# A change to a kernel

A Trainium2 kernel in raw Bass. Each change is traced through the code before it is run; then its result is given, and at the end why.

## The inputs

From the reference program:

~~~python
D_MODEL = 1024
BATCH = 1
SEQ = 1024
DEPTH = 1
DEC_BATCH = 8
DEC_SEQ = 16
PAST_LEN = 256
CHUNK = 64
HEAD_DIM = 64
ATTN_SCALE = HEAD_DIM ** -0.5
NEG_INF = -1e30
EPS = 1e-6
A_HEADS = 8
A_WIDTH = A_HEADS * HEAD_DIM
A_BACK_CHUNKS = 8
A_PAST = A_BACK_CHUNKS * CHUNK
A_BAND = (A_BACK_CHUNKS + 1) * CHUNK
REL_CLIP = 256
REL_SIZE = (CHUNK - 1) + REL_CLIP + 1
B_HEADS = 8
B_KV_HEADS = 2
B_GROUP = B_HEADS // B_KV_HEADS
B_WIDTH = B_HEADS * HEAD_DIM
B_KV_WIDTH = B_KV_HEADS * HEAD_DIM
B_WINDOW = 128
B_BACK_CHUNKS = B_WINDOW // CHUNK
B_PAST = B_BACK_CHUNKS * CHUNK
B_BAND = (B_BACK_CHUNKS + 1) * CHUNK
MIX_WIDTH = A_WIDTH + B_WIDTH
IN_WIDTH = 3 * A_WIDTH + B_WIDTH + 2 * B_KV_WIDTH
PEER_HEADS = 8
N_KEYS = 128
N_EXPERTS = N_KEYS * N_KEYS
PEER_TOPK = 16
D_KEY = 256
D_HALF = D_KEY // 2
PEER_BLOCK = 128
kernel_name = "hymba_chunk_band_swa_peer_stream_step"
_drawn_inputs = setup_inputs
def setup_inputs(seed: int = 0) -> dict:
    key = jax.random.key(seed)
    ks = jax.random.split(key, 20)
    f32 = jnp.float32
    la = min(A_PAST, PAST_LEN)
    lb = min(B_WINDOW, PAST_LEN)
    def nrm(k, shape, scale):
        return jax.random.normal(k, shape, f32) * scale
    return {
        "x_prompt": nrm(ks[0], (BATCH, SEQ, D_MODEL), 1.0),
        "x_sample": nrm(ks[1], (DEC_BATCH, DEC_SEQ, D_MODEL), 1.0),
        "cache_a_k": nrm(ks[2], (DEPTH, DEC_BATCH, la, A_HEADS, HEAD_DIM), 1.0),
        "cache_a_v": nrm(ks[3], (DEPTH, DEC_BATCH, la, A_HEADS, HEAD_DIM), 1.0),
        "cache_b_k": nrm(ks[4], (DEPTH, DEC_BATCH, lb, B_KV_HEADS, HEAD_DIM), 1.0),
        "cache_b_v": nrm(ks[5], (DEPTH, DEC_BATCH, lb, B_KV_HEADS, HEAD_DIM), 1.0),
        "norm1_g": 1.0 + nrm(ks[6], (DEPTH, D_MODEL), 0.02),
        "w_in": nrm(ks[7], (DEPTH, D_MODEL, IN_WIDTH), D_MODEL ** -0.5),
        "rel_bias": nrm(ks[8], (DEPTH, A_HEADS, REL_SIZE), 0.1),
        "sinks": nrm(ks[9], (DEPTH, B_HEADS), 0.5),
        "out_norm_a_g": 1.0 + nrm(ks[10], (DEPTH, A_WIDTH), 0.02),
        "out_norm_b_g": 1.0 + nrm(ks[11], (DEPTH, B_WIDTH), 0.02),
        "w_out": nrm(ks[12], (DEPTH, MIX_WIDTH, D_MODEL), MIX_WIDTH ** -0.5),
        "norm2_g": 1.0 + nrm(ks[13], (DEPTH, D_MODEL), 0.02),
        "w_query": nrm(ks[14], (DEPTH, D_MODEL, PEER_HEADS * D_KEY), D_MODEL ** -0.5),
        "sub_keys": nrm(ks[15], (DEPTH, PEER_HEADS, 2, N_KEYS, D_HALF), D_HALF ** -0.5),
        "expert_u": nrm(ks[16], (DEPTH, N_EXPERTS, D_MODEL), D_MODEL ** -0.5),
        "expert_v": nrm(ks[17], (DEPTH, N_EXPERTS, D_MODEL), PEER_HEADS ** -0.5),
        "norm_f_g": 1.0 + nrm(ks[18], (D_MODEL,), 0.02),
    }
def setup_inputs(seed=0):
    import zlib
    import numpy as np
    out = dict(_drawn_inputs(seed))
    spreads = {}
    factors = {'out_norm_a_g': 9.629, 'out_norm_b_g': 9.61, 'norm2_g': 8.95, 'norm_f_g': 8.414}
    for name, (base, spread) in spreads.items():
        noise = np.random.default_rng([zlib.crc32(name.encode()), seed]).standard_normal(out[name].shape)
        drawn = base * np.exp(spread * noise) if base else spread * noise
        out[name] = __import__('jax').numpy.asarray(drawn.astype(out[name].dtype))
    for name, factor in factors.items():
        out[name] = (out[name] * factor).astype(out[name].dtype)
    return out
~~~

## The kernel

This version passes the check below. Parts that the changes do not touch are left out, as marked.

~~~python
import concourse.bass as bass
from concourse import mybir
from concourse.alu_op_type import AluOpType as ALU
from contextlib import ExitStack
F32 = mybir.dt.float32
U32 = mybir.dt.uint32
BF16 = mybir.dt.bfloat16
ACT = mybir.ActivationFunctionType
AX_X = mybir.AxisListType.X
P = 128
D = 1024
KD = D // P
HD = 64
H = 8
AW = H * HD
NT_PROMPT = 8
NT = 9
W_IN = 3 * AW + AW + 4 * HD
A_BLK = 5
A_KEYS = A_BLK * P
B_KEYS = 2 * P
STREAMS = 8
FR = 16
# ... lines 24 to 54 left out
select_length = sum(STEP_LENGTH[s[0]] for s in SELECTION)
before = 0
# ... lines 57 to 65 left out
for s in SELECTION:
    slot = 0
    while spent >= sum(FIRST_SHARE[:slot + 1]) and slot < 7:
        slot += 1
    FIRST_AT.setdefault(slot, []).append(s)
    spent += STEP_LENGTH[s[0]]
ARENA = 56000
# ... lines 73 to 80 stand in the diff
S_KEYS = S_B.stop
class Chain:
    def __init__(self, eng, sem):
        self.eng, self.sem, self.n = eng, sem, 0
# ... lines 85 to 91 left out
    def pass_on(self):
        self.eng.sem_inc(self.sem, 1)
# ... lines 94 to 97 left out
def invert_rms(dve, ch, r, squares, tmp, width):
    v, q = tmp[:, 0, :], tmp[:, 1, :]
    ch.mark(dve.tensor_scalar(v, squares, 1.0 / width, EPS, ALU.mult, ALU.add))
    ch.mark(dve.reciprocal(r, r))
    ch.settle()
    ch.mark(dve.tensor_tensor(q, r, r, ALU.mult))
    ch.settle()
    ch.mark(dve.tensor_tensor(q, q, v, ALU.mult))
    ch.settle()
    ch.mark(dve.tensor_scalar(q, q, -0.5, 1.5, ALU.mult, ALU.add))
    ch.settle()
# ... lines 109 to 115 stand in the diff
    ctx = ExitStack()
    with ctx:
        def sem(name):
            return ctx.enter_context(nc.semaphore(name))
        PS = ctx.enter_context(nc.psum_tensor("PS", [P, 8, 512], F32))
# ... lines 121 to 137 left out
        w_in_sb = carve(KD, W_IN)
        w_query_sb = arena_t[:, 0:KD * 2048].rearrange("p (a b) -> p a b", a=KD)
        subk_sb = arena_t[:, KD * 2048:KD * 2048 + 16 * P].rearrange("p (a b) -> p a b", a=16)
        shared_top = top[0]
        RING_AT = shared_top
        w_out_sb = carve(KD, D)
# ... lines 144 to 165 left out
        oT = carve(KD, P)
        qT = carve(KD * P + FR)
# ... lines 168 to 170 left out
        g1_sb = carve(KD)
        g_ab_sb = carve(KD)
# ... lines 173 to 175 left out
        rstd = carve(3)
# ... lines 177 to 184 left out
        v_0, vb_0, vb_1 = carve(AW), carve(P), carve(P)
        top[0] += 3
        ROWS_AT = top[0]
        x_sb = [carve(D), carve(D), x_2]
        z = carve(Z_IN)
        xT = carve(KD, P)
        sc = [carve(A_KEYS) for _ in range(4)]
        xn = carve(KD, P)
        v_ring = [v_0] + [carve(AW) for _ in range(V_RING - 1)]
        vb_ring = [vb_0, vb_1, carve(P)]
        xn_flat = xn.rearrange("p a b -> p (a b)")
        PT, OA, OB, OB_SAMPLE, SSQ, UNIT = 4, 6, 2, 7, 5, 7
# ... lines 197 to 203 stand in the diff
        pool_chain = sem("pool_chain")
# ... lines 205 to 212 stand in the diff
        kv_stored = sem("kv_stored")
        qkT_psum = sem("qkT_psum")
        qT_ready = sem("qT_ready")
# ... lines 216 to 311 left out
        ACC, Q_BANK, K_BANK = 0, 6, 7
# ... lines 313 to 348 left out
        def xb(n):
            b = 2 + 2 * (n % 2)
            return PS[:, b:b + 2, :].rearrange("p a b -> p (a b)")
# ... lines 352 to 363 stand in the diff
                sp.dma_start(sink_sb[:, 0:H], sinks[0:1, :].broadcast_to([P, H])).then_inc(const_in, 16)
                sp.dma_start(sink_sb[:, H:H + 2], sink_rows).then_inc(const_in, 16)
                sp.dma_start(bias_a_sb, bias_a).then_inc(const_in, 16)
                sp.dma_start(bias_b_sb, bias_b).then_inc(const_in, 16)
                sp.dma_start(w_out_sb, w_out.rearrange("(k p) n -> p k n", p=P)).then_inc(w_out_in, 16)
                def store_kv(t):
                    sp.wait_ge(z_ready, 5 * t + 5)
                    sample = t == NT_PROMPT
                    rows = slice(0, P) if sample else slice((t - 4) * P, (t - 3) * P)
                    sp.dma_start((ak_s if sample else ak_p)[rows, :], z[:, AW:2 * AW]).then_inc(kv_stored, 16)
                    sp.dma_start((av_s if sample else av_p)[rows, :], v_ring[t % V_RING]).then_inc(kv_stored, 16)
                    if t >= NT_PROMPT - 1:
                        sp.dma_start(bk_s if sample else bk_p, z[:, 3 * AW:Z_IN]).then_inc(kv_stored, 16)
                        sp.dma_start(bv_s if sample else bv_p, vb_ring[t % VB_RING]).then_inc(kv_stored, 16)
                def store_h(t):
                    sp.wait_ge(h_ready, 4 * t + 4)
                    sp.dma_start(h_dram[t * P:(t + 1) * P, :], x_sb[t % 3]).then_inc(h_stored, 16)
                    sp.wait_ge(h_stored, 16 * t + 16)
                def load_keys(b):
                    q = cache_k_in[b % 2]
                    sp.dma_start(ckT_sb[b % 2].rearrange("p a b -> p (a b)"), ckT[b * P:(b + 1) * P, :]).then_inc(q, 16)
                    sp.dma_start(ckbT_sb[b % 2], ckbT[b * P:(b + 1) * P, :]).then_inc(q, 16)
                def load_values(b):
                    q, fr = cache_v_in[b % 2], slice(b * FR, (b + 1) * FR)
                    sp.dma_start(cv_sb[b % 2], cv[b * CA:(b + 1) * CA, :].rearrange("(a p) c -> p a c", p=P)).then_inc(q, 16)
                    sp.dma_start(cvb_sb[b % 2], cvb[b * P:(b + 1) * P, :]).then_inc(q, 16)
# ... lines 390 to 402 left out
                for t in range(NT_PROMPT):
                    if t >= 4:
                        store_kv(t)
                    if t >= 1:
                        store_h(t - 1)
# ... lines 408 to 413 stand in the diff
                sp.dma_start(bias_s_sb, bias_s).then_inc(bias_s_in, 16)
                load_keys(0)
# ... lines 416 to 419 left out
                sp.wait_ge(qkT_psum, 4 * NT)
                sp.dma_start(g2_bc, g2[0:1, :].broadcast_to([P, D])).then_inc(g2_in, 16)
# ... lines 422 to 431 left out
                sp.dma_start(gf_bc, gf[0:1, :].broadcast_to([P, D])).then_inc(gf_in, 16)
                for t in range(NT):
                    if t + 1 < NT:
                        spread(t + 1)
                    if t >= 1:
                        store(t - 1)
                        if t + 2 < NT:
# ... lines 439 to 441 left out
                store(NT - 1)
                sp.wait_ge(y_stored, 16 * NT)
            @block.gpsimd
            def _(pool):
# ... lines 446 to 448 left out
                pool.memset(eps, EPS).then_inc(ident_ready, 1)
                pool.wait_ge(ident_ready, 1)
# ... lines 451 to 456 stand in the diff
                pool.wait_ge(masks, 2)
                pool.wait_ge(const_in, 16 * 5)
                pool.memset(bias_a_sb[0:64, :, A_KEYS - 64:A_KEYS], NEG).then_inc(masks, 1)
# ... lines 460 to 465 stand in the diff
                pool.dma_start(subk_sb.rearrange("p a b -> p (a b)"), subk).then_inc(w_query_ready, 16)
                pool.wait_ge(kv_stored, 16 * 14)
# ... lines 468 to 476 left out
                for c in range(3):
                    if c:
                        pool.wait_ge(pick_ready, c)
                    rows = slice(32 * c, 32 * c + 32)
                    pool.affine_select(out=pick[rows, :], in_=pick[rows, :], compare_op=ALU.not_equal, fill=1.0,
                                       base=0, pattern=[[-1, 32]], channel_multiplier=1).then_inc(pick_ready, 1)
                pool.wait_ge(pick_ready, 3)
                for t in range(NT):
                    pool.wait_ge(routed, t + 1)
                    for o in range(SLOTS):
# ... lines 487 to 489 left out
                        if n == 0:
                            pool.wait_ge(do_psum, STREAMS)
                            pool.wait_ge(ssq_psum, NT)
                        if n == RING - FIRST_BLOCK:
                            pool.wait_ge(wo_psum, 4 * NT)
# ... lines 495 to 501 left out
            def _(act):
                def norm(t):
# ... lines 504 to 531 stand in the diff
                        act.mul(qT[:, 4 * P * half:4 * P * (half + 1)], PS[:, bank, :], SCALE).then_inc(qT_ready, 1)
                def exps(t, m):
                    w = width(t, m)
# ... lines 535 to 542 left out
                def evacuate(t, m):
                    w = min(width(t, m), 4 * P)
                    for h in range(2):
                        act.wait_ge(pT_psum, 16 * t + 2 * m + h + 1)
                        act.wait_ge(o_psum, 8 * t + m)
                        act.copy(pT[:, h, 0:w // P, :].rearrange("p a b -> p (a b)"), PS[:, PT + h, 0:w]).then_inc(pT_ready, 1)
                def evacuate_own(t, m):
                    act.wait_ge(own_psum, owns(8 * t + m))
                    act.copy(pT[:, :, A_BLK - 1, :], PS[:, PT, 0:2 * P].rearrange("p (a b) -> p a b", a=2))\
                       .then_inc(own_ready, 1)
# ... lines 553 to 559 stand in the diff
                        act.wait_ge(wo_psum, 4 * t)
                    half = slice(4 * g, 4 * g + 4)
                    act.copy(oT[:, half, :].rearrange("p a b -> p (a b)"), PS[:, bank, :]).then_inc(oT_ready, 1)
                    act.wait_ge(oT_ready, 2 * t + g + 1)
                    squares_of = xn if t < NT_PROMPT else sq_s
                    act.activation(squares_of[:, half, :], oT[:, half, :], ACT.Square).then_inc(sq_ready, 1)
                def out_rms(t):
                    act.wait_ge(sso_ready, t + 1)
                    act.activation(rstd[:, 1:3], ss[:, 1:3], ACT.Sqrt, bias=eps, scale=1.0 / AW).then_inc(rmso_ready, 1)
                def stream(b):
                    for r in range(2):
                        s = sc_s[2 * (b % 2) + r]
                        for g, cols in enumerate((S_A, S_B)):
                            c = 4 * (b % 2) + 2 * g + r
                            act.wait_ge(dnm_ready, b + 1)
                            act.activation(s[:, cols], s[:, cols], ACT.Exp, bias=nm[:, c:c + 1],
# ... lines 576 to 579 left out
                def stream_turned(b):
                    for r in range(2):
# ... lines 582 to 584 left out
                        act.copy(pT[:, r, 0:3, :].rearrange("p a b -> p (a b)"), PS[:, PT + r, 0:3 * P]).then_inc(dpT_ready, 1)
                        act.copy(pT[0:48, r, 3, :], PS[0:48, PT + r, 3 * P:4 * P]).then_inc(dpT_ready, 1)
                def route(t, step, k=0):
                    p = t % 2
                    queries_in, keys_in = (Q_FIRST, K_FIRST) if t == 0 else (Q_BANK, K_BANK)
                    if step == "norm":
                        act.wait_ge(h_in[t % 3], 16 * (t // 3) + 16)
                        if t == 0:
                            act.wait_ge(kv_stored, 16 * 14)
                            act.wait_ge(qkT_psum, 4 * NT)
# ... lines 595 to 604 left out
                    if step == "q":
                        act.wait_ge(q_psum, 4 * t + k + 1)
                        act.copy(qT2.rearrange("p a b -> p (a b)"), PS[:, queries_in, :]).then_inc(q_ready, 1)
                    if step == "keys":
# ... lines 609 to 613 left out
                        at = 4 * (k % 2)
                        act.copy(s_sb[:, at:at + 4, :].rearrange("p a b -> p (a b)"), PS[:, keys_in, :])\
# ... lines 616 to 619 left out
                    if step == "turned":
                        act.wait_ge(turn_psum, 2 * t + 2)
                        act.copy(gate_T[p], PS[:, keys_in, 0:P]).then_inc(gate_T_ready, 1)
                        act.wait_ge(gate_T_ready, t + 1)
                def squares(t):
                    act.wait_ge(acc_free, t + 1)
                    act.wait_ge(split_ready, 3 * min(t + 3, NT))
                    act.wait_ge(x2T_psum, min(t + 3, NT))
                    act.activation(x2, hb[t % 3], ACT.Square, accum_out=ss2[:, 1:2]).then_inc(ssf_ready, 1)
                    act.wait_ge(ssf_ready, t + 1)
                    act.activation(rstd2[:, 1:2], ss2[:, 1:2], ACT.Sqrt, bias=eps, scale=1.0 / D)\
# ... lines 631 to 633 left out
                for k in PIECES:
                    piece(0, k)
                queries(0)
                norm(1)
                for t in range(NT_PROMPT):
                    exps(t, 0)
                    for m in range(8):
                        if m < 7:
# ... lines 642 to 650 stand in the diff
                    queries(t + 1)
                    out_rms(t)
                    if t + 2 < NT:
# ... lines 654 to 672 left out
                for t in range(NT):
                    for f in range(FOURS):
                        if t + 1 < NT:
# ... lines 676 to 685 left out
                        for g in range(4):
                            tok = 32 * g + f
                            act.activation(wz[n % 2][:, g, 31:32], a_gelu[n % 2][:, g:g + 1], ACT.Copy,
                                           scale=gate_T[t % 2][:, tok:tok + 1]).then_inc(wgt_ready, 1)
                squares(NT - 1)
            @block.vector
            def _(dve):
# ... lines 693 to 706 stand in the diff
                    dve.wait_ge(qkT_psum, 4 * t + 2)
                    dve.tensor_copy(k_to, PS[:, 1, :].rearrange("p (a b) -> p a b", a=4)).then_inc(kT_ready, 1)
                    dve.wait_ge(qkT_psum, 4 * t + 4)
                    dve.tensor_copy(kb_all[:, slot] if t < NT_PROMPT else kb_new, PS[:, SSQ, 0:P]).then_inc(kT_ready, 1)
                def out_rms(t):
# ... lines 712 to 714 left out
                    invert_rms(dve, ch, rstd[:, 1:3], ss[:, 1:3], newton, AW)
                def residual(t, i):
                    group, half, bank = out_place(t, i)
                    cols = slice(512 * half, 512 * half + 512)
# ... lines 719 to 721 left out
                    dve.scalar_tensor_tensor(out=x_sb[t % 3][:, cols], in0=PS[:, bank, :], scalar=rstd[:, 1 + group:2 + group],
                                             in1=x_sb[t % 3][:, cols], op0=ALU.mult, op1=ALU.add).then_inc(h_ready, 1)
# ... lines 724 to 746 left out
                def normalise(t, m):
# ... lines 748 to 755 left out
                    for h in range(2):
                        s = sc[2 * (m % 2) + h][:, 0:w]
                        dve.tensor_scalar(s, s, rcp[:, 2 * m + h:2 * m + h + 1], None, ALU.mult).then_inc(p_ready, 1)
# ... lines 759 to 774 left out
                def stream_normalise(b):
# ... lines 776 to 783 left out
                    for r in range(2):
                        for g, cols in enumerate((S_A, S_B)):
                            s, c = sc_s[2 * q + r][:, cols], 4 * q + 2 * g + r
                            dve.tensor_scalar(s, s, rcp[:, c:c + 1], None, ALU.mult).then_inc(dp_ready, 1)
# ... lines 788 to 805 left out
                def route(t, step, k=0, h=0):
                    p = t % 2
                    hs = slice(QSP * k, QSP * (k + 1))
                    if step == "norm":
# ... lines 810 to 814 left out
                        dve.scalar_tensor_tensor(out=x2, in0=hb[t % 3], scalar=rstd2[:, 0:1], in1=g2_bc,
                                                 op0=ALU.mult, op1=ALU.mult).then_inc(x2_ready, 1)
# ... lines 817 to 826 left out
                    if step == "halves":
# ... lines 828 to 833 left out
                        if h == 3:
                            dve.sem_inc(halves_done, 1)
                    if step == "sums":
# ... lines 837 to 844 left out
                        at = 0
# ... lines 846 to 864 left out
                    if step == "experts":
# ... lines 866 to 868 left out
                        ch.mark(dve.tensor_tensor(onehot, rank.unsqueeze(1).broadcast_to([P, TOPK, CAND]),
                                                  fi[:, l, :].unsqueeze(2).broadcast_to([P, TOPK, CAND]), ALU.is_equal))
                        ch.settle()
                        ch.mark(dve.tensor_tensor(onehot, onehot,
                                                  expert_of[:, l, :].unsqueeze(1).broadcast_to([P, TOPK, CAND]), ALU.mult))
# ... lines 874 to 877 left out
                    if step == "shift":
                        dve.tensor_tensor(gate.rearrange("p (h k) -> p h k", h=H), fv,
                                          fv[:, :, 0:1].broadcast_to([P, H, TOPK]), ALU.subtract).then_inc(g_shift, 1)
                    if step == "gates":
# ... lines 882 to 887 left out
                        dve.tensor_tensor(g3, g3, gden.unsqueeze(2).broadcast_to([P, H, TOPK]), ALU.mult)\
# ... lines 889 to 897 left out
                def finish(t):
                    dve.wait_ge(rmsf_ready, t + 1)
                    if t == 0:
                        dve.wait_ge(gf_in, 16)
                    invert_rms(dve, ch, rstd2[:, 1:2], ss2[:, 1:2], newton2, D)
# ... lines 903 to 912 stand in the diff
                dve.wait_ge(masks, 4)
                for t in range(NT_PROMPT):
                    if t:
# ... lines 916 to 918 left out
                        residual(t - 1, 3)
                    for m in range(8):
# ... lines 921 to 928 stand in the diff
                                dve.tensor_scalar(w_out_sb[:, k, :], w_out_sb[:, k, :], g_ab_sb[:, k:k + 1], None, ALU.mult)\
                                   .then_inc(gw_ready, 1)
# ... lines 931 to 934 left out
                    if t + 2 < NT:
# ... lines 936 to 961 left out
                for t in range(NT):
                    for f in range(FOURS):
                        n = t * FOURS + f
                        steps = DVE_AT.get(f, ()) if t + 1 < NT else ()
# ... lines 966 to 973 left out
                collect(NT - 1)
                finish(NT - 1)
            @block.tensor
# ... lines 977 to 1006 stand in the diff
                        pe.wait_ge(s_read, 16 * t)
                        pe.wait_ge(pT_ready, 16 * t)
                    for bank, z0 in ((0, 0), (1, AW), (PT, 2 * AW)):
                        for k in range(4):
                            mm = tr(bank, k, z[:, z0 + k * P:z0 + (k + 1) * P])
                        mm.then_inc(qkT_psum, 1)
                    if t:
                        out_squares(t - 1)
                    tr(SSQ, 0, z[:, 3 * AW:Z_IN]).then_inc(qkT_psum, 1)
                def out_squares(t):
                    for g in range(2):
                        pe.wait_ge(sq_ready, 2 * t + g + 1)
                        for k in range(4):
                            squares_of = xn if t < NT_PROMPT else sq_s
                            mm = pe.matmul(PS[:, SSQ, 2 * P + g:2 * P + g + 1], squares_of[:, 4 * g + k, :], ones,
                                           start=(k == 0), stop=(k == 3))
                    mm.then_inc(ssq_psum, 1)
                def scores(t, m):
# ... lines 1025 to 1033 left out
                    for at in range(0, w, 4 * P):
                        n = min(w - at, 4 * P)
                        for h in range(2):
                            rows = slice(64 * h, 64 * h + 64)
                            keys = k_all[rows, m, k0 + at:k0 + at + n] if m < 4 else kb_all[rows, k0:k0 + n]
                            bank = 2 * h + at // (4 * P) if m < 4 else h
                            mm = pe.matmul(PS[:, bank, 0:n], qT[rows, m * P:(m + 1) * P], keys, start=True, stop=True)
                    mm.then_inc(s_psum, 1)
                def turn(t, m):
# ... lines 1043 to 1047 left out
                    for h in range(2):
# ... lines 1049 to 1051 left out
                        for k in range(min(width(t, m) // P, 4)):
                            mm = tr(PT + h, k, sc[2 * (m % 2) + h][:, k * P:(k + 1) * P])
                        mm.then_inc(pT_psum, 1)
                def turn_own(t, m):
                    pe.wait_ge(pT_ready, 2 * (8 * t + m) + 1)
                    for h in range(2):
                        mm = tr(PT, h, sc[2 * (m % 2) + h][:, 4 * P:A_KEYS])
                    mm.then_inc(own_psum, 1)
                def weigh(t, m):
# ... lines 1061 to 1064 left out
                    if m == 0:
                        pe.wait_ge(z_ready, 5 * t + 5)
                        if t:
                            pe.wait_ge(h_ready, 4 * t - 1)
                    for k in range(n):
                        for h in range(2):
# ... lines 1071 to 1076 left out
                            mm = pe.matmul(out, v, pT[:, h, k, :], start=(k == 0), stop=(k == n - 1))
                    mm.then_inc(o_psum, 1)
                def out_project(t, i):
                    group, half, bank = out_place(t, i)
                    pe.wait_ge(oT_ready, 2 * t + 2)
                    if t == 0:
                        pe.wait_ge(gw_ready, KD)
                    if bank == UNIT and t < NT_PROMPT:
                        pe.wait_ge(z_ready, 5 * t + 10)
                    for k in range(4 * group, 4 * group + 4):
                        mm = pe.matmul(PS[:, bank, :], oT[:, k, :], w_out_sb[:, k, 512 * half:512 * half + 512],
                                       start=(k % 4 == 0), stop=(k % 4 == 3))
                    mm.then_inc(wo_psum, 1)
                def stream_scores(b):
# ... lines 1091 to 1100 left out
                    for c0, n, rhs, chunk in ((0, CA, lambda rows, j: ckT_sb[p][rows, j, :], 0),
# ... lines 1102 to 1104 left out
                        for j in range(4):
                            for r in range(2):
                                rows, q0 = slice(64 * r, 64 * r + 64), (chunk + j) * P + b * FR
                                mm = pe.matmul(PS[32 * j:32 * j + 32, r, c0:c0 + n], qT[rows, q0:q0 + 2 * FR],
                                               rhs(rows, j), start=True, stop=True)
                    mm.then_inc(ds_psum, 1)
# ... lines 1111 to 1121 left out
                def stream_values(b):
# ... lines 1123 to 1127 left out
                    for j in range(4):
                        at = slice(j * P + b * FR, j * P + b * FR + FR)
# ... lines 1130 to 1135 left out
                    for i in range(2):
                        for r in range(2):
# ... lines 1138 to 1142 left out
                            mm = pe.matmul(out, v, w, start=(i == 0), stop=(i == 1))
                    mm.then_inc(do_psum, 1)
                def spread_x(n):
# ... lines 1146 to 1148 left out
                    if n == 0:
                        pe.wait_ge(routed, 1)
                        pe.wait_ge(gate_T_ready, 1)
                        pe.wait_ge(sso_ready, NT)
# ... lines 1153 to 1157 left out
                    for c in range(2):
                        mm = pe.matmul(PS[:, 2 + 2 * (n % 2) + c, :], pick[0:96, j:j + 1].broadcast_to([96, P]),
                                       x3[t % 2][0:96, g, 512 * c:512 * c + 512], start=True, stop=True)
                    mm.then_inc(xb_ready, 1)
                def weigh_experts(n, c):
                    t, f = n // FOURS, n % FOURS
                    if c == 0:
# ... lines 1165 to 1167 left out
                        if n == 0:
                            pe.wait_ge(h_ready, 4 * NT)
                    for g in range(4):
                        r = (4 * n + g) % RING
                        mm = pe.matmul(PS[32 * g:32 * g + 32, ACC + c, :], wz[n % 2][:, g, 31 - f:63 - f],
                                       uv[r][:, D + 512 * c:D + 512 * c + 512], start=(f == 0), stop=(f == FOURS - 1))
                    if c == 1:
                        mm.then_inc(four_used, 1)
                def route(t, step, k=0, l=0):
                    queries_in, keys_in = (Q_FIRST, K_FIRST) if t == 0 else (Q_BANK, K_BANK)
                    if step == "x2T":
# ... lines 1179 to 1184 left out
                        for j in range(KD):
                            mm = pe.transpose(PS[:, queries_in + j // 4, (j % 4) * P:(j % 4 + 1) * P],
                                              x2[:, j * P:(j + 1) * P], ident)
                        mm.then_inc(x2T_psum, 1)
                    if step == "q":
                        if t == 0 and l == 0 and k == 0:
                            pe.wait_ge(w_query_ready, 16 * (KD + 1))
# ... lines 1192 to 1196 left out
                        for j in range(KD):
                            mm = pe.matmul(PS[:, queries_in, l * P:(l + 1) * P], w_query_sb[:, j, c:c + P], x2T[:, j, :],
                                           start=(j == 0), stop=(j == KD - 1))
                        if l == 3:
                            mm.then_inc(q_psum, 1)
                    if step == "keys":
# ... lines 1203 to 1205 left out
                        for l in range(4):
                            mm = pe.matmul(PS[:, keys_in, l * P:(l + 1) * P], qT2[:, l, :], subk_sb[:, 4 * k + l, :],
                                           start=True, stop=True)
                        mm.then_inc(key_psum, 1)
                    if step == "turn":
                        pe.wait_ge(eidx_ready, H * t + H)
                        pe.transpose(PS[:, queries_in, 0:P], eidx, ident).then_inc(turn_psum, 1)
                        pe.wait_ge(gate_ready, t + 1)
# ... lines 1214 to 1231 stand in the diff
                    pe.wait_ge(masks, 4)
                    turn_qk(t + 1)
                    for i in range(3):
# ... lines 1235 to 1261 left out
                for t in range(NT):
# ... lines 1263 to 1273 left out
def kernel(x_prompt, x_sample, cache_a_k, cache_a_v, cache_b_k, cache_b_v, norm1_g, w_in, rel_bias, sinks,
           out_norm_a_g, out_norm_b_g, w_out, norm2_g, w_query, sub_keys, expert_u, expert_v, norm_f_g):
    import numpy as np
# ... lines 1277 to 1279 left out
    def turned_b(a):
        return a.reshape(2, 4, 64, *a.shape[1:]).swapaxes(0, 1).reshape(a.shape)
    rel = np.asarray(rel_bias)[0]
    dist = 512 + np.arange(128)[:, None] - np.arange(640)[None, :]
    bias_a = rel[:, np.clip(dist, -63, 256) + 63].transpose(1, 0, 2)
    slope = 2.0 ** -np.arange(1, 9, dtype=np.float32)
    q, c = np.arange(128)[:, None], np.arange(256)[None, :]
    outside = (c // 64 < q // 64) | (c // 64 > q // 64 + 2)
    bias_b = np.where(outside[:, None, :], np.float32(-1e30),
                      -slope[None, :, None] * np.abs(128 + q - c).astype(np.float32)[:, None, :]).astype(np.float32)
    frame = np.arange(16)[:, None]
    rel_s = rel[:, np.clip(256 + frame - np.arange(272)[None, :], -63, 256) + 63]
    alibi_s = -slope[:, None, None] * np.abs(128 + frame - np.arange(144)[None, :]).astype(np.float32)[None]
    bias_s = np.zeros((4, 32, 2, 432), np.float32)
    sink_rows = np.zeros((4, 32, 2), np.float32)
    for j in range(4):
        for r in range(2):
            bias_s[j, :16, r, 0:272] = rel_s[2 * j + r]
            bias_s[j, :16, r, 288:304] = alibi_s[4 * r + j][:, 128:144]
            bias_s[j, :16, r, 304:432] = alibi_s[4 * r + j][:, 0:128]
            sink_rows[j, :16, r] = np.asarray(sinks)[0, 4 * r + j]
    w = np.asarray(w_in)[0]
    qb = w[:, 1536:2048].reshape(1024, 2, 4, 64).transpose(0, 2, 1, 3).reshape(1024, 512)
    w = np.concatenate([w[:, :1536], qb, w[:, 2048:]], axis=1)
    ck = np.asarray(cache_a_k)[0].transpose(0, 2, 3, 1).reshape(8, 4, 128, 256).transpose(0, 2, 1, 3)
# ... lines 1305 to 1310 stand in the diff
        "cvb": np.asarray(cache_b_v)[0].reshape(8 * 128, 128),
        "g1": np.asarray(norm1_g)[0].reshape(8, 128).T,
        "w_in": w,
        "bias_a": bias_a, "bias_b": bias_b, "bias_s": bias_s.reshape(128, 2, 432),
        "sinks": np.asarray(sinks).reshape(2, 4).T.reshape(1, 8),
        "sink_rows": sink_rows.reshape(128, 2),
        "g_ab": np.concatenate([np.asarray(out_norm_a_g)[0], turned_b(np.asarray(out_norm_b_g)[0])]).reshape(8, 128).T,
        "w_out": np.concatenate([np.asarray(w_out)[0, :512], turned_b(np.asarray(w_out)[0, 512:])]),
        "g2": np.asarray(norm2_g),
        "w_query": np.asarray(w_query)[0],
        "subk": np.asarray(sub_keys)[0].transpose(3, 0, 1, 2).reshape(128, 2048),
        "experts": np.concatenate([np.asarray(expert_u)[0], np.asarray(expert_v)[0]], axis=1),
        "gf": np.asarray(norm_f_g).reshape(1, 1024),
# ... lines 1324 to 1326 left out
    for name, a in arrays.items():
        a = np.ascontiguousarray(a)
# ... lines 1329 to 1337 left out
    return tuple(np.asarray(r[f"out_{i}"]).reshape(s) for i, s in enumerate(final))
~~~

## The check

Each version is built for the chip and then run in the instruction-level simulator with its race detector on. The run must end, and the outputs must be finite and agree with the reference within bounds. A version can fail by a data race, a semaphore race, a deadlock, NaN or inf, wrong values, a read of memory that it has not written, or a refusal by the build. The simulator fills memory that was never written with NaN and refuses most reads of bytes that still belong to an earlier tile.

## Change 1, to the kernel above

~~~diff
--- before.py
+++ after.py
@@ -73,8 +73,15 @@
 V_RING, VB_RING = 6, 3
 Z_IN = 3 * AW + P
 BLOCKS = (0, 1, 3, 4, 2)
-PIECES = range(7)
-PIECE_AT = {m: m for m in PIECES}
+PIECES = range(5)
+FILL = ((2, 4), (2, 4), (4, 2), (2, 4), (2, 2), (2, 2), (2, 2), (2, 2))
+FILL_SAMPLE = ((2, 6), (2, 6), (2, 6), (2, 6), (2, 6), (0, 0), (0, 0), (0, 0))
+def fill(t, m, behind):
+    counts = FILL if t + 1 < NT_PROMPT else FILL_SAMPLE
+    first = sum(sum(c) for c in counts[:m]) + (counts[m][0] if behind else 0)
+    return [(i // KD, i % KD) for i in range(first, first + counts[m][behind])]
+def ends(t, m, behind):
+    return [k for k, j in fill(t, m, behind) if j == KD - 1]
 OUT_ORDER = ((1, 0, 2), (1, 1, 3), (0, 0, 6), (0, 1, 7))
 OUT_ORDER_SAMPLE = ((1, 0, 0), (1, 1, 1), (0, 0, 6), (0, 1, 7))
 S_A, S_B = slice(0, CA + FR), slice(CA + 2 * FR, CA + 3 * FR + CB)
@@ -109,7 +116,7 @@
     ch.mark(dve.tensor_tensor(r, r, q, ALU.mult))
     ch.settle()
 def build(nc, ins, outs):
-    (x_prompt, x_sample, ckT, cv, ckbT, cvb, g1, w_in, bias_a, bias_b, bias_s, sinks, sink_rows,
+    (x_prompt, x_sample, xT_in, ckT, cv, ckbT, cvb, g1, w_in, bias_a, bias_b, bias_s, sinks, sink_rows,
      g_ab, w_out, g2, w_query, subk, experts, gf) = ins
     (y_p, y_s, ak_p, av_p, bk_p, bv_p, ak_s, av_s, bk_s, bv_s) = outs
     h_dram = nc.dram_tensor("h_scratch", (NT * P, D), F32, kind="Internal").ap()
@@ -197,7 +204,7 @@
         Q_FIRST, K_FIRST = 2, 3
         const_in = sem("const_in")
         g1_in = sem("g1_in")
-        w_in_in = [sem(f"w_in_in{c}") for c in range(5)]
+        w_in_in = [[sem(f"w_in_in{c}_{half}") for half in range(2)] for c in range(5)]
         w_out_in = sem("w_out_in")
         x_in = [sem(f"x_in{p}") for p in range(3)]
         masks = sem("masks")
@@ -205,8 +212,8 @@
         dve_chain = sem("dve_chain")
         ss_ready = sem("ss_ready")
         rms_ready = sem("rms_ready")
-        xn_ready = sem("xn_ready")
-        xT_psum = sem("xT_psum")
+        rstd_ready = sem("rstd_ready")
+        xT_loaded = sem("xT_loaded")
         xT_ready = sem("xT_ready")
         proj_psum = sem("proj_psum")
         z_ready = sem("z_ready")
@@ -352,12 +359,21 @@
         with nc.Block() as block:
             @block.sync
             def _(sp):
-                sp.dma_start(x_sb[0], x_prompt[0:P, :]).then_inc(x_in[0], 16)
+                def load_turned(t):
+                    if t:
+                        sp.wait_ge(proj_psum, 5 * t)
+                    sp.dma_start(xT.rearrange("p a b -> p (a b)"), xT_in[t * P:(t + 1) * P, :]).then_inc(xT_loaded, 16)
                 w_v = w_in.rearrange("(k p) n -> p k n", p=P)
                 sp.dma_start(g1_sb, g1).then_inc(g1_in, 16)
+                load_turned(0)
                 for c in BLOCKS:
                     cols = slice(512 * c, min(512 * c + 512, W_IN))
-                    sp.dma_start(w_in_sb[:, :, cols], w_v[:, :, cols]).then_inc(w_in_in[c], 16)
+                    for half in range(2):
+                        ks = slice(4 * half, 4 * half + 4)
+                        sp.dma_start(w_in_sb[:, ks, cols], w_v[:, ks, cols]).then_inc(w_in_in[c][half], 16)
+                    if c == BLOCKS[0]:
+                        sp.dma_start(x_sb[0], x_prompt[0:P, :]).then_inc(x_in[0], 16)
+                load_turned(1)
                 sp.dma_start(x_sb[1], x_prompt[P:2 * P, :]).then_inc(x_in[1], 16)
                 sp.dma_start(x_sb[2], x_prompt[2 * P:3 * P, :]).then_inc(x_in[2], 16)
                 sp.dma_start(g_ab_sb, g_ab).then_inc(const_in, 16)
@@ -408,6 +424,8 @@
                         if t + 2 < NT:
                             rows = x_prompt[(t + 2) * P:(t + 3) * P, :] if t + 2 < NT_PROMPT else x_sample
                             sp.dma_start(x_sb[(t + 2) % 3], rows).then_inc(x_in[(t + 2) % 3], 16)
+                    if t + 2 < NT:
+                        load_turned(t + 2)
                 sp.dma_start(hb[0], h_dram[0:P, :]).then_inc(h_in[0], 16)
                 store_kv(NT_PROMPT)
                 sp.wait_ge(s_read, 16 * NT_PROMPT)
@@ -451,6 +469,12 @@
                 pool.affine_select(out=ident, in_=ident, compare_op=ALU.not_equal, fill=1.0, base=0,
                                    pattern=[[-1, P]], channel_multiplier=1).then_inc(ident_ready, 1)
                 pool.wait_ge(ident_ready, 2)
+                def gain(t):
+                    if t == 0:
+                        pool.wait_ge(g1_in, 16)
+                    pool.wait_ge(xT_loaded, 16 * (t + 1))
+                    pool.tensor_tensor(xT, xT, g1_sb.unsqueeze(2).broadcast_to([P, KD, P]), ALU.mult).then_inc(xT_ready, 1)
+                gain(0)
                 pool.memset(ones, 1.0).then_inc(masks, 1)
                 pool.wait_ge(masks, 1)
                 pool.memset(qT[:, KD * P:KD * P + FR], 0.0).then_inc(masks, 1)
@@ -460,6 +484,8 @@
                 pool.wait_ge(masks, 3)
                 pool.memset(bias_a_sb[64:P, :, 0:64], NEG).then_inc(masks, 1)
                 pool.wait_ge(masks, 4)
+                for t in range(1, NT):
+                    gain(t)
                 pool.wait_ge(proj_psum, 5 * NT)
                 for k in range(KD):
                     pool.dma_start(w_query_sb[:, k, :], w_query[k * P:(k + 1) * P, :]).then_inc(w_query_ready, 16)
@@ -504,28 +530,26 @@
                     act.wait_ge(x_in[t % 3], 16 * (t // 3) + 16)
                     if t >= 2:
                         act.wait_ge(ssq_psum, t - 1)
-                    if t:
-                        act.wait_ge(xT_psum, 2 * t)
                     act.activation(xn_flat, x_sb[t % 3], ACT.Square, accum_out=ss[:, 0:1]).then_inc(ss_ready, 1)
                     act.wait_ge(ss_ready, t + 1)
                     act.activation(rstd[:, 0:1], ss[:, 0:1], ACT.Sqrt, bias=eps, scale=1.0 / D).then_inc(rms_ready, 1)
                 def piece(t, k):
-                    if k < 2:
-                        return
-                    c = BLOCKS[k - 2]
-                    act.wait_ge(proj_psum, 5 * t + k - 1)
+                    c, scale = BLOCKS[k], rstd[:, 0:1]
+                    act.wait_ge(proj_psum, 5 * t + k + 1)
+                    if k == 0:
+                        act.wait_ge(rstd_ready, t + 1)
                     if c == 1 and t >= 5:
                         act.wait_ge(kv_stored, 32 * (t - 4) if t < NT_PROMPT else 16 * 10)
                     if c in (2, 4) and t >= 2:
                         act.wait_ge(o_psum, 8 * (t - 1))
                     if c == 2:
-                        act.copy(v_ring[t % V_RING], PS[:, UNIT, :]).then_inc(z_ready, 1)
+                        act.activation(v_ring[t % V_RING], PS[:, UNIT, :], ACT.Copy, scale=scale).then_inc(z_ready, 1)
                     elif c == 4:
-                        act.copy(vb_ring[t % VB_RING], PS[:, UNIT, P:2 * P])
-                        act.copy(z[:, 3 * AW:Z_IN], PS[:, UNIT, 0:P]).then_inc(z_ready, 1)
+                        act.activation(vb_ring[t % VB_RING], PS[:, UNIT, P:2 * P], ACT.Copy, scale=scale)
+                        act.activation(z[:, 3 * AW:Z_IN], PS[:, UNIT, 0:P], ACT.Copy, scale=scale).then_inc(z_ready, 1)
                     else:
                         at = {0: 0, 1: AW, 3: 2 * AW}[c]
-                        act.copy(z[:, at:at + AW], PS[:, UNIT, :]).then_inc(z_ready, 1)
+                        act.activation(z[:, at:at + AW], PS[:, UNIT, :], ACT.Copy, scale=scale).then_inc(z_ready, 1)
                 def queries(t):
                     for i, (bank, half) in enumerate(((0, 0), (PT, 1))):
                         act.wait_ge(qkT_psum, 4 * t + 2 * i + 1)
@@ -553,7 +577,6 @@
                 def output(t, g, bank):
                     if t < NT_PROMPT:
                         act.wait_ge(o_psum, 8 * t + 4 + 4 * g)
-                        act.wait_ge(xT_psum, 2 * t + 4)
                     else:
                         act.wait_ge(do_psum, STREAMS)
                     if t:
@@ -642,9 +665,11 @@
                             exps(t, m + 1)
                         if m == 4:
                             output(t, 0, OA)
+                        for k in ends(t, m, 0):
+                            piece(t + 1, k)
                         evacuate(t, m)
-                        if m in PIECE_AT:
-                            piece(t + 1, PIECE_AT[m])
+                        for k in ends(t, m, 1):
+                            piece(t + 1, k)
                         if has_own(t, m):
                             evacuate_own(t, m)
                     output(t, 1, OB)
@@ -693,14 +718,10 @@
                 ch = Chain(dve, dve_chain)
                 def norm(t):
                     dve.wait_ge(rms_ready, t + 1)
+                    if t:
+                        dve.wait_ge(z_ready, 5 * t)
                     invert_rms(dve, ch, rstd[:, 0:1], ss[:, 0:1], newton[:, :, 0:1], D)
-                    dve.tensor_scalar(xn_flat, x_sb[t % 3], rstd[:, 0:1], None, ALU.mult).then_inc(xn_ready, 1)
-                def piece(t, k):
-                    if k < 2:
-                        dve.wait_ge(xT_psum, 2 * t + k + 1)
-                        dve.tensor_tensor(xT[:, 4 * k:4 * k + 4, :], PS[:, UNIT, :].rearrange("p (b c) -> p b c", c=P),
-                                          g1_sb[:, 4 * k:4 * k + 4].unsqueeze(2).broadcast_to([P, 4, P]),
-                                          ALU.mult).then_inc(xT_ready, 1)
+                    dve.sem_inc(rstd_ready, 1)
                 def keys(t):
                     slot = slice(t * P, (t + 1) * P)
                     k_to = k_all[:, :, slot] if t < NT_PROMPT else k_new
@@ -903,10 +924,7 @@
                     ch.restart()
                     dve.scalar_tensor_tensor(out=hb[t % 3], in0=hb[t % 3], scalar=rstd2[:, 1:2], in1=gf_bc,
                                              op0=ALU.mult, op1=ALU.mult).then_inc(y_ready, 1)
-                dve.wait_ge(g1_in, 16)
                 norm(0)
-                for k in PIECES:
-                    piece(0, k)
                 keys(0)
                 norm(1)
                 dve.wait_ge(const_in, 16 * 5)
@@ -921,8 +939,6 @@
                         normalise(t, m)
                         if m < 7:
                             reduce(t, m + 1)
-                        if m in PIECE_AT:
-                            piece(t + 1, PIECE_AT[m])
                         if t == 0 and m == 3:
                             dve.wait_ge(w_out_in, 16)
                             for k in range(KD):
@@ -977,30 +993,24 @@
             def _(pe):
                 def tr(bank, k, src):
                     return pe.transpose(PS[:, bank, k * P:(k + 1) * P], src, ident)
-                def piece(t, k):
-                    if k < 2:
-                        if k == 0:
-                            pe.wait_ge(xn_ready, t + 1)
+                def project(t, k, j):
+                    c = BLOCKS[k]
+                    if t == 0:
+                        if j % 4 == 0:
+                            pe.wait_ge(w_in_in[c][j // 4], 16)
+                    if j == 0:
+                        if k:
+                            pe.wait_ge(z_ready, 5 * t + k)
+                        else:
+                            pe.wait_ge(xT_ready, t + 1)
                             if t >= 2:
                                 pe.wait_ge(h_ready, 4 * (t - 1))
-                        else:
-                            pe.wait_ge(xT_ready, 2 * t + 1)
-                        for j in range(4):
-                            mm = tr(UNIT, j, xn[:, 4 * k + j, :])
-                        mm.then_inc(xT_psum, 1)
-                        return
-                    c = BLOCKS[k - 2]
-                    if t == 0:
-                        pe.wait_ge(w_in_in[c], 16)
-                    if k == 2:
-                        pe.wait_ge(xT_ready, 2 * t + 2)
-                    else:
-                        pe.wait_ge(z_ready, 5 * t + k - 2)
+                                pe.wait_ge(z_ready, 5 * t)
                     w = min(512, W_IN - 512 * c)
-                    for j in range(KD):
-                        mm = pe.matmul(PS[:, UNIT, 0:w], xT[:, j, :], w_in_sb[:, j, 512 * c:512 * c + w],
-                                       start=(j == 0), stop=(j == KD - 1))
-                    mm.then_inc(proj_psum, 1)
+                    mm = pe.matmul(PS[:, UNIT, 0:w], xT[:, j, :], w_in_sb[:, j, 512 * c:512 * c + w],
+                                   start=(j == 0), stop=(j == KD - 1))
+                    if j == KD - 1:
+                        mm.then_inc(proj_psum, 1)
                 def turn_qk(t):
                     pe.wait_ge(z_ready, 5 * t + 4)
                     if t:
@@ -1214,18 +1224,21 @@
                         pe.transpose(PS[:, keys_in, 0:P], gate, ident).then_inc(turn_psum, 1)
                 pe.wait_ge(ident_ready, 2)
                 for k in PIECES:
-                    piece(0, k)
+                    for j in range(KD):
+                        project(0, k, j)
                 turn_qk(0)
                 scores(0, 0)
                 for t in range(NT_PROMPT):
                     for m in range(8):
                         if m < 7:
                             scores(t, m + 1)
+                        for k, j in fill(t, m, 0):
+                            project(t + 1, k, j)
                         if m:
                             weigh(t, m - 1)
                         turn(t, m)
-                        if m in PIECE_AT:
-                            piece(t + 1, PIECE_AT[m])
+                        for k, j in fill(t, m, 1):
+                            project(t + 1, k, j)
                         if has_own(t, m):
                             turn_own(t, m)
                     weigh(t, 7)
@@ -1305,6 +1318,8 @@
     arrays = {
         "x_prompt": np.asarray(x_prompt).reshape(1024, 1024),
         "x_sample": np.asarray(x_sample).reshape(128, 1024),
+        "xT": np.concatenate([np.asarray(x_prompt).reshape(1024, 1024), np.asarray(x_sample).reshape(128, 1024)])
+              .reshape(9, 128, 8, 128).transpose(0, 3, 2, 1).reshape(9 * 128, 1024),
         "ckT": ck.reshape(1024, 1024),
         "cv": np.asarray(cache_a_v)[0].reshape(8 * 256, 512),
         "ckbT": np.asarray(cache_b_k)[0].transpose(0, 2, 3, 1).reshape(8 * 128, 128),
~~~

### Trace

1. Hunks in order.
- Constants: `PIECES` becomes 5; `FILL`, `FILL_SAMPLE`, `fill` and `ends` are new.
- `build`: new input `xT_in`.
- Semaphores: `w_in_in` becomes 5x2; `xn_ready` and `xT_psum` go; `rstd_ready` and `xT_loaded` come.
- SP: `load_turned` into `xT`, half-block weight loads, `x_sb[0]` after the first block.
- Pool: `gain(t)` multiplies `xT` in place.
- ACT: `norm` and `output` lose `xT_psum` waits; `piece` scales by `rstd[:, 0:1]` from bank 7; its placement uses `ends`.
- DVE: no `xn` write, no pieces; `norm` gains a `z_ready` wait and a `sem_inc`.
- PE: `project(t, k, j)` issues single matmuls at `fill` places.
- Host: array `"xT"`.

2. Do the fills cover the work? `FILL` sums to 6+6+6+6+4+4+4+4 = 40 = 5 blocks x 8. `FILL_SAMPLE` is 5x8 = 40. For `FILL`, block ends i = 7, 15, 23, 31, 39 fall at m1 front, m2 front, m3 behind, m5 behind, m7 behind. For the sample tile they fall behind m0 to m4.

3. Layout and arithmetic. The host reshape (9, token, k, p), transposed to (9, p, k, token), gives rows of 1024 = k*128+token, which matches `xT[:, j, :]` as the stationary operand. PSUM rows are tokens, so a `[P,1]` `rstd` scale is right. `g1_sb` is [p, k], broadcast over tokens. The key sits after `x_sample`, as in `ins`. `ACT.Copy` with a pointer scale is already used for `gate_T`, and ScalarE may read PSUM. The Pool multiply touches SBUF only, and each core stays on its own partitions.

4. Who writes `xT`, and when? Load 0 fills it; `gain(0)` waits for `g1_in` 16 and `xT_loaded` 16; PE waits for `xT_ready` 1. Load 1 waits for `proj_psum` 5, so the last matmul of tile 0 has finished. The middle trip, tile 5, waits for 25; the last, tile 8, for 40. Each DMA is issued only after the earlier one was consumed, so `xT_loaded` cannot be filled by two loads in flight.

5. Can startup hang on `load_turned(1)`, which stands before the constants? Reaching `proj_psum` 5 needs `w_in`, g1, `xT` 0, the identity, `x_sb[0]` and `rstd_ready` 1. All their DMAs are issued earlier; `x_sb[0]` comes inside the block loop. Pool reaches `gain(0)` before its `const_in` wait, and DVE runs `norm(0)` before its own. After the load the constants follow, `masks` reaches 4, and `gain(1)` runs. No cycle is found.

6. Can the SP loop hang? Iteration t ends with `load_turned(t+2)`, waiting for `proj_psum` 5(t+2), reached at PE's tile t, m7. The next use is tile t+1, m0. At t=7, ACT's block c=1 waits for `kv_stored` 160. `store_kv(7)` follows `load_turned(8)`, whose wait of 40 is met before tile 7, and itself needs `z_ready` 40. This moves.

7. Could PE and ACT wait on each other in the interleave? Prompt tile: i=8 (m1 behind) needs ACT `piece` k0, placed after `exps(t,2)`; PE issued `scores(t,2)` and i=7 earlier. i=16 (m2 behind) needs k1, after `exps(t,3)`: the same shape. i=24 (m4 front) needs k2, placed after `evacuate(t,3)`, which wants `turn(t,3)` and `o_psum` 8t+3 from `weigh(t,2)`, both issued at m3. i=32 (m6 front) needs k3 behind `evacuate(t,5)`: `turn(t,5)` and `weigh(t,4)` were issued at m5. On that path `output(t,0)` wants `weigh(t,3)`, issued at m4 after i=24 and i=25, and k2 precedes it on ACT. Sample fill: i=8 at m1 front needs k0 after `evacuate(7,0)`; i=32 at m4 front needs k3 after `evacuate(7,3)`. Both are available. `turn_own` follows the behind-fill on PE, while ACT takes the piece before `evacuate_own`, so the orders agree.

8. Bank 7 holds an open sum across other matmuls. Does anything else write it or clear its bits? The Trainium skill's page on PSUM says `first_mm` clears a whole bank over its quadrants. Scores use banks 0-3, turns 4-5, `SSQ` 5, `OA` 6, `OB` 2; `OB_SAMPLE` 7 belongs to the sample's later values. `out_project(t,3)` uses 7 but waits for `z_ready` 5t+10. Tile T's first matmul waits for `h_ready` 4(T-1), so that residual has been read.

9. At T=1 the `z_ready` 5 wait is absent, since `if t >= 2` holds it. Can `project(1,0,0)` overwrite bank 7 while ACT reads block c=2? `turn_qk(0)` waits only for 4. However, `queries(0)` follows `piece(0,4)` on ACT, and `scores(0,0)` consumes the `qT` that it writes. The `qT_ready` wait there is in omitted lines, but the passing kernel needs one for `qT`. ScalarE is strict FIFO per the TensorE page, and the unmarked `vb_ring` copy relies on the same completion order. So the overwrite has an ordering path, less direct than at later tiles.

10. `rstd[:, 0:1]` now lives through five pieces. ACT `norm(t+1)` rewrites it after `piece(t, 4)` on the same queue, behind its wait for `ss_ready` t+2, which the Square issued after that piece raises; the DVE inversion waits for `rms_ready` t+2 and `z_ready` 5(t+1). `piece(t,0)` waits for `rstd_ready` t+1, raised after `ch.settle()` by `invert_rms`, so a sequencer increment is not early. The same wait protects `ss[:, 0:1]` from the next Square.

11. ACT's removed `xT_psum` waits guarded `xn` against PE transposes, which are gone. What remains is `out_squares` reading `xn`: `norm(t)` waits for `ssq_psum` t-1, and `output(t,·)` comes after scores issued behind `out_squares(t-1)`. `x_sb` loses its DVE norm reader; its reload still follows `store_h`.

12. Overwrites by pieces moved earlier. `z` q columns at tile t m1: `turn_qk(t)` precedes the projections on PE, so `proj_psum` covers it. K columns wait for `kv_stored` 32(T-4); for T=5 that is 32, exactly `store_kv(4)`. V slots: T=8 takes slot 2 (tile 2), outside tile 7's band, with `o_psum` 56 waited.

13. Each `w_in_in` half receives one DMA, and PE waits at j=0 and j=4. Net semaphore growth is five; the total cannot be formed. No printed line still names `xn_ready`, `xT_psum` or `PIECE_AT`; omitted lines cannot be checked.

14. Weighing: no fault is found. The riskiest new access is the reuse of bank 7 by `project(1,0,0)`, ordered through ACT's queue and the `qT` handoff; for later tiles `pe.wait_ge(z_ready, 5 * t)` closes it. Rounding before PEER top-k changes slightly, a small remaining risk. The forecast is a pass.

Verdict before the run: it passes the check (chance of passing: 82 in 100).

### Result

The version passed the check. It also gave the right result on a Trainium2 chip.

## Why change 1 passed

A near version failed with a semaphore race:

~~~text
SemaphoreRace: PE (I-17240) waits for semaphore $104 w_in_in0 >= 16, which can be met by SP (I-54) (incremented it to 16) and also by SP (I-55) (incremented it to 32): on hardware the wait may pass after either.
~~~

From that version to this one:

~~~diff
--- before.py
+++ after.py
@@ -205,5 +205,5 @@
         const_in = sem("const_in")
         g1_in = sem("g1_in")
-        w_in_in = [sem(f"w_in_in{c}") for c in range(5)]
+        w_in_in = [[sem(f"w_in_in{c}_{half}") for half in range(2)] for c in range(5)]
         w_out_in = sem("w_out_in")
         x_in = [sem(f"x_in{p}") for p in range(3)]
@@ -371,5 +371,5 @@
                     for half in range(2):
                         ks = slice(4 * half, 4 * half + 4)
-                        sp.dma_start(w_in_sb[:, ks, cols], w_v[:, ks, cols]).then_inc(w_in_in[c], 16)
+                        sp.dma_start(w_in_sb[:, ks, cols], w_v[:, ks, cols]).then_inc(w_in_in[c][half], 16)
                     if c == BLOCKS[0]:
                         sp.dma_start(x_sb[0], x_prompt[0:P, :]).then_inc(x_in[0], 16)
@@ -998,5 +998,5 @@
                     if t == 0:
                         if j % 4 == 0:
-                            pe.wait_ge(w_in_in[c], 16 * (j // 4 + 1))
+                            pe.wait_ge(w_in_in[c][j // 4], 16)
                     if j == 0:
                         if k:
~~~

The place most easily broken is the first trip of the weight loads. Each block of `w_in_sb` now arrives as two DMAs, and `project` reads k-slices 0-3 before 4-7. In the near version both halves incremented one semaphore per block, and PE waited for `16 * (j // 4 + 1)`. The message shows the race on the first block: PE's wait for `w_in_in0 >= 16` can be met by I-54 or by I-55. In the near version only the two half loads of block 0 increment that semaphore, so these are the two halves.

The deciding rule is in the message and on the DMA page: several SDMA engines make up one DMA's 16, so two DMAs in flight on one semaphore can fill the count before either has fully landed. The first four matmuls could then read weights not yet loaded.

Here `.then_inc(w_in_in[c][half], 16)` gives each half its own semaphore, and `pe.wait_ge(w_in_in[c][j // 4], 16)` can be met only by the DMA that fills those slices. The earlier kernel had one DMA per block semaphore.

The buffer `xT` has one semaphore for nine loads but never two in flight: `load_turned(t)` waits for `proj_psum` 5t, which needs `xT_ready` t, which needs `xT_loaded` 16t.

The trace in hindsight. The forecast was right. Step 13 names the deciding fact, "Each w_in_in half receives one DMA", but in one line, without saying that a shared semaphore would race; step 4 does make that argument for `xT_loaded`. Recounted: both fill tables sum to 40, the block ends fall where step 2 puts them, and 25, 40, 32, 160 and 56 agree with the code. Step 9 rested on a `qT_ready` wait in left-out lines, and step 10 on the body of `settle`. The passing run found no race at bank 7 and no PEER rounding outside the bounds, and the chip result was right too. It does not display the omitted wait.

To carry over. When one load is split into pieces so that a consumer can start on the first, check that each piece waited for separately while another is in flight has its own semaphore and that the consumer waits on the one for the slices it reads; a staged count on a semaphore shared by DMAs in flight together does not tell which DMA landed.
